# A change to a kernel

A Trainium2 kernel in Tile. Each change is traced through the code before it is run; then its result is given, and at the end why.

## The inputs

From the reference program:

~~~python
D_MODEL = 1024
BATCH = 1
SEQ = 1024
DEPTH = 1
MEM_TOKENS = 256
S5_WIDTH = D_MODEL // 4
S5_GROUP_CH = 16
S5_GROUPS = S5_WIDTH // S5_GROUP_CH
S5_STATE = 64
S5_MAX_RE = -1e-4
S5_DT_MIN = 1e-3
S5_DT_MAX = 1e-1
MLA_HEADS = 8
MLA_NOPE_DIM = 64
MLA_ROPE_DIM = 32
MLA_QK_DIM = MLA_NOPE_DIM + MLA_ROPE_DIM
MLA_V_DIM = 64
MLA_Q_RANK = D_MODEL // 4
MLA_KV_RANK = D_MODEL // 4
ROPE_THETA = 10000.0
Q_BLOCK = 128
XATTN_HEADS = 4
XATTN_HEAD_DIM = D_MODEL // XATTN_HEADS
MLP_HIDDEN = 4 * D_MODEL
LN_EPS = 1e-5
RMS_EPS = 1e-6
NEG_INF = -1e30
POS_OFFSET_MAX = 4096
DN_ALPHA = (2.0 * DEPTH) ** 0.25
DN_BETA = (8.0 * DEPTH) ** -0.25
IN_S5 = S5_WIDTH
IN_Q = MLA_Q_RANK
IN_KV = MLA_KV_RANK
IN_KR = MLA_ROPE_DIM
IN_GATE = 2 * D_MODEL
IN_WIDTH = IN_S5 + IN_Q + IN_KV + IN_KR + IN_GATE
kernel_name = "hybrid_s5_mla_gated_deepnorm_layer"
_first_inputs = setup_inputs
_narrow_inputs = setup_inputs
~~~

The reference program's inputs, by name, type and shape:

~~~text
x: float32 [1, 1024, 1024]
mem: float32 [1, 256, 1024]
positions: int32 [1, 1024]
ln_in_g: float32 [1024]
ln_in_b: float32 [1024]
w_in: float32 [1, 1024, 2848]
s5_lam_re: float32 [1, 16, 64]
s5_lam_im: float32 [1, 16, 64]
s5_log_dt: float32 [1, 16]
s5_b_re: float32 [1, 16, 64, 16]
s5_b_im: float32 [1, 16, 64, 16]
s5_c_re: float32 [1, 16, 16, 64]
s5_c_im: float32 [1, 16, 16, 64]
s5_d: float32 [1, 256]
w_glu: float32 [1, 256, 2048]
q_norm_g: float32 [1, 256]
w_uq: float32 [1, 256, 768]
kv_norm_g: float32 [1, 256]
w_ukv: float32 [1, 256, 1024]
w_oa: float32 [1, 512, 1024]
w_o: float32 [1, 1024, 1024]
ln1_g: float32 [1, 1024]
ln1_b: float32 [1, 1024]
w_xq: float32 [1, 1024, 1024]
w_xk: float32 [1, 1024, 1024]
w_xv: float32 [1, 1024, 1024]
w_xo: float32 [1, 1024, 1024]
ln2_g: float32 [1, 1024]
ln2_b: float32 [1, 1024]
w_up: float32 [1, 1024, 4096]
w_down: float32 [1, 4096, 1024]
ln3_g: float32 [1, 1024]
ln3_b: float32 [1, 1024]
~~~

## The kernel

This version passes the check below. Parts that the changes do not touch are left out, as marked.

~~~python
import itertools
import math
from contextlib import ExitStack
import numpy as np
import concourse.bass as bass
import concourse.tile as tile
from concourse import mybir
F32 = mybir.dt.float32
FR = mybir.dt.float32r
BF = mybir.dt.bfloat16
I32 = mybir.dt.int32
AF = mybir.ActivationFunctionType
ALU = mybir.AluOpType
AX = mybir.AxisListType
T = 1024
D = 1024
NT = 8
G, PST, H = 16, 64, 16
ALPHA = 2.0 ** 0.25
LN_EPS = 1e-5
RMS_EPS = 1e-6
C_ID, C_DELTA, C_INV = 0, 128, 144
C_W = 160
S_LR, S_LI, S_DT, S_D, S_BR, S_BI, S_CR, S_CI = 0, 8, 16, 24, 40, 168, 296, 424
# ... lines 25 to 32 left out
class ByK:
    def __init__(self, slots):
        self.s = slots
    def get(self, k, t0, n):
        return self.s[k][0][:, t0:t0 + n], self.s[k][1][:, t0:t0 + n]
class ByHalf:
    def __init__(self, halves):
        self.s = halves
    def get(self, k, t0, n):
        h, l = self.s[t0 // 512][k // 2]
        o = (k % 2) * 512 + t0 % 512
        return h[:, o:o + n], l[:, o:o + n]
# ... lines 45 to 54 stand in the diff
SUMP = ((4, 1),) * 6
class K:
    def __init__(self, tc, ctx, a):
        self.tc, self.nc, self.a = tc, tc.nc, a
        self.cst = ctx.enter_context(tc.tile_pool(name="sc", bufs=1)).tile([128, C_W], F32, name="cst")
        self.pool = ctx.enter_context(tc.tile_pool(name="sb", bufs=1))
        self.sp = ctx.enter_context(tc.tile_pool(name="sp", bufs=1))
        self.ps = ctx.enter_context(tc.tile_pool(name="ps", bufs=1, space=bass.MemoryType.PSUM))
# ... lines 63 to 68 left out
    def slot(self, tag="a"):
        return self.pool.tile([128, 1024], F32, tag=tag, bufs=self.NB[tag], name=self.nm("s" + tag))
# ... lines 71 to 75 left out
    def bank(self):
        return self.ps.tile([128, 512], F32, tag="ps1", bufs=self.NB["ps1"], name=self.nm("b"))
    def bank2(self):
        return self.ps.tile([128, 1024], F32, tag="ps2", bufs=self.NB["ps2"], name=self.nm("bb"))
    def split_w(self, src, cols=1024, tag="w"):
        nc = self.nc
        if cols <= 512:
            z = self.slot(tag)
            hi, lo = z[:, 0:512], z[:, 512:1024]
        else:
            hi, lo = self.slot(tag), self.slot(tag)
        raw = self.slot(self.rawtag)
        self.last_dma = nc.sync.dma_start(raw[:, :cols], src)
        nc.scalar.copy(hi[:, :cols].bitcast(FR), raw[:, :cols])
        self.nsw += 1
        (nc.vector if self.rawtag == "a" and self.nsw % SWV == 0 else nc.gpsimd).tensor_sub(lo[:, :cols].bitcast(FR), raw[:, :cols], hi[:, :cols])
        return hi, lo
    def set_plan(self, plan):
        self.plan, self.pos, self.ready = plan, 0, {}
    def w(self, key, ahead=2):
        want = [i for i, e in enumerate(self.plan) if e and e[0] == key][0] + ahead
        while self.pos < len(self.plan) and self.pos <= want:
            e = self.plan[self.pos]
            if e is None:
                if key in self.ready:
                    break
            elif e[0] not in self.ready:
                src = e[1]
                if len(src.shape) == 3:
                    src = src.rearrange("p k n -> p (k n)")
                self.ready[e[0]] = self.split_w(src, e[2])
            self.pos += 1
        return self.ready.pop(key)
    def mm3(self, out, A, B, start, stop):
        mm = self.nc.tensor.matmul
        mm(out, A[0].bitcast(FR), B[0].bitcast(FR), start=start, stop=False)
        mm(out, A[0].bitcast(FR), B[1].bitcast(FR), start=False, stop=False)
        mm(out, A[1].bitcast(FR), B[0].bitcast(FR), start=False, stop=stop)
    nrs = 0
    def rsqrt(self, v, n):
        nc = self.nc
        self.nrs += 1
        if self.nrs in RSA:
# ... lines 119 to 124 left out
            nc.vector.scalar_tensor_tensor(y, t, 1.5, y, op0=ALU.add, op1=ALU.mult)
# ... lines 126 to 130 left out
        nc.vector.tensor_scalar(yi, yi, -1, 0x5F3759DF, op0=ALU.mult, op1=ALU.add)
        for _ in range(3):
            nc.vector.tensor_mul(t, y, y)
            nc.vector.scalar_tensor_tensor(t, t, -0.5, v, op0=ALU.mult, op1=ALU.mult)
            nc.vector.scalar_tensor_tensor(y, t, 1.5, y, op0=ALU.add, op1=ALU.mult)
# ... lines 136 to 140 left out
    def ln_stats(self, tiles, apply=True, sts=None, act=0):
        nc = self.nc
        n = len(tiles)
        mv = self.small([128, 8, 2], tag="mv", bufs=4)
        for i, x in enumerate(tiles):
# ... lines 146 to 159 left out
    def ln_tile(self, x, st, act, c=None):
        nc = self.nc
        V, A = nc.vector, nc.scalar
        c = self.small([128, 8], tag="lt", bufs=8) if c is None else c
# ... lines 164 to 166 left out
        V.tensor_scalar(v, v, LN_EPS, None, op0=ALU.add)
# ... lines 168 to 170 left out
        V.tensor_scalar(u, u, v, -3.0, op0=ALU.mult, op1=ALU.add)
# ... lines 172 to 177 left out
    def to_feature(self, tiles, ks, scale, bias, dst, spill=None):
        nc = self.nc
        for k in ks:
            b = self.bank()
            for j, x in enumerate(tiles):
                nc.tensor.transpose(b[:, j * 128:(j + 1) * 128], x[:, k * 128:(k + 1) * 128], self.ident)
            hi, lo = dst(k)
            t = t2 = self.half()
            if len(hi.shape) == 3:
                b, t = (z.rearrange("p (s c) -> p s c", s=4) for z in (b, t))
            sc, bi = scale[:, k:k + 1], None if bias is None else bias[:, k:k + 1]
            for z in (hi.bitcast(FR), t):
                if z is t and k % 2:
                    nc.vector.tensor_scalar(z, b, sc, 0.0 if bi is None else bi, op0=ALU.mult, op1=ALU.add)
                elif bi is None:
# ... lines 193 to 195 left out
            (nc.gpsimd if k % 3 == 2 else nc.vector).tensor_sub(lo.bitcast(FR), t, hi)
            if spill:
                nc.sync.dma_start(spill(k), t2)
    def ln_T(self, tiles, voff, dst, spill=None):
        self.to_feature(tiles, range(8), self.vec[:, voff:voff + 8], self.vec[:, voff + 8:voff + 16], dst, spill)
    def ln_half(self, tiles, voff):
        sl = [(self.slot(), self.slot()) for _ in range(4)]
        def dst(k):
            o = (k % 2) * 512
# ... lines 205 to 233 stand in the diff
        def load(nh):
            return [self.w((wname, kp, nh)) for kp in kps]
        def one(t, nh, W):
            b = self.bank()
            for i, kp in enumerate(kps):
                for j in range(2):
                    w = (W[i][0][:, j * 512:(j + 1) * 512], W[i][1][:, j * 512:(j + 1) * 512])
# ... lines 241 to 243 left out
        if whole:
            W = [load(0), load(1)]
            for t in range(NT):
                one(t, 0, W[0])
                one(t, 1, W[1])
        else:
            for nh in range(2):
                W = load(nh)
                for t in range(NT):
                    one(t, nh, W)
    def ln_quarters(self, tiles, voff):
        nc, sl = self.nc, [self.slot() for _ in range(4)]
        sc, bi = self.vec[:, voff:voff + 8], self.vec[:, voff + 8:voff + 16]
        for k in range(8):
            if k % 2 == 0:
                b2 = self.bank2()
            b = b2[:, (k % 2) * 512:(k % 2 + 1) * 512]
            for j, x in enumerate(tiles):
                nc.tensor.transpose(b[:, j * 128:(j + 1) * 128], x[:, k * 128:(k + 1) * 128], self.ident)
            z = sl[k // 2][:, (k % 2) * 512:(k % 2 + 1) * 512]
            if k % 4 < LNV:
                nc.vector.tensor_scalar(z, b, sc[:, k:k + 1], bi[:, k:k + 1], op0=ALU.mult, op1=ALU.add)
# ... lines 266 to 268 left out
    def load_q(self, views, tag):
        r = []
        for v in views:
            t = self.slot(tag)
            self.last_dma = self.nc.sync.dma_start(t, v)
            r.append(t)
        return r
    def op_split(self, tag, x, y=None, op=None, cfg=((6, 1), (99, 0))):
        nc = self.nc
        V, A, GP = nc.vector, nc.scalar, nc.gpsimd
# ... lines 279 to 286 stand in the diff
                P.append(self.bank2())
                A.copy(P[c], x[c])
            for c in range(2):
                self.nsum += 1
                T.append(P[c] if self.nsum % cfg[1][0] < cfg[1][1] else self.tpool.tile([128, 1024], F32, tag="t2", bufs=3, name=self.nm("t")))
                V.tensor_tensor(T[c], P[c], y[c], op=op)
            for c in range(2):
                A.copy(H[c][0].bitcast(FR), T[c])
            for c in range(2):
                (V if T[c] is P[c] else GP).tensor_sub(H[c][1].bitcast(FR), T[c], H[c][0])
# ... lines 297 to 305 stand in the diff
           "4": (("22",), ("21", "-", "11"), (("11", 1), ("21", 1))),
# ... lines 307 to 313 stand in the diff
                M[ab][k] = M[ab][k]()
            return M[ab][k]
        def load(m):
            for ab, sp in zip("AB", self.STR[m]):
                for k in sp[::2]:
                    if getattr(M[ab][k], "dma", False):
                        q(ab, k)
        def prep(m, sides="AB"):
            for ab, sp, tag in zip("AB", self.STR[m], (tagA, tagB)):
                if ab not in sides or (m, ab) in st:
# ... lines 324 to 330 stand in the diff
                o = self.bank()
                for k in range(4):
                    self.mm3(o, tuple(z[:, i * 128:(i + 1) * 128] for z in a[k]), b[k], k == 0, k == 3)
                for c, plus in self.STR[m][2]:
                    evac(c, ALU.add if plus else ALU.subtract, i, o)
        return [(lambda m=m: load(m), lambda *s, m=m: prep(m, *s), lambda m=m: run(m)) for m in order]
    def chain(self, prods):
        n = len(prods)
        for i in range(-2, n):
            for d, j in ((2, 0), (1, 1), (0, 2)):
                if 0 <= i + d < n:
                    prods[i + d][j]()
                    if j:
                        yield i if j == 2 else -1
    def exp_small(self, x, n, tmp):
        nc = self.nc
        V = nc.vector
        k, r, p, e = tmp
        V.tensor_scalar(x, x, -175.0, 100.0, op0=ALU.max, op1=ALU.min)
        V.tensor_scalar(k, x, 1.4426950408889634, 12582912.0, op0=ALU.mult, op1=ALU.add)
        V.tensor_scalar(k, k, 12582912.0, None, op0=ALU.subtract)
        V.scalar_tensor_tensor(r, k, -0.693359375, x, op0=ALU.mult, op1=ALU.add)
        V.scalar_tensor_tensor(r, k, 2.12194440e-4, r, op0=ALU.mult, op1=ALU.add)
        V.tensor_scalar(p, r, 1.0 / 5040, 1.0 / 720, op0=ALU.mult, op1=ALU.add)
        for c in (1.0 / 120, 1.0 / 24, 1.0 / 6, 0.5, 1.0):
            V.tensor_mul(p, p, r)
            V.tensor_scalar(p, p, c, None, op0=ALU.add)
        V.tensor_mul(p, p, r)
        V.tensor_scalar(p, p, 1.0, None, op0=ALU.add)
        V.tensor_scalar(e, k, 0.5, 12582912.0, op0=ALU.mult, op1=ALU.add)
        V.tensor_scalar(e, e, 12582912.0, None, op0=ALU.subtract)
        V.tensor_sub(k, k, e)
        for z in (e, k):
            V.tensor_scalar(z, z, 127.0, 8388608.0, op0=ALU.add, op1=ALU.mult)
# ... lines 365 to 368 left out
    def sincos(self, s, c, x, tmp):
        V = self.nc.vector
        q, p, m = tmp
        V.tensor_scalar(q, x, INV2PI, 12582912.0, op0=ALU.mult, op1=ALU.add)
        V.tensor_scalar(q, q, 12582912.0, None, op0=ALU.subtract)
        for c0 in PIO2:
            V.scalar_tensor_tensor(x, q, -c0, x, op0=ALU.mult, op1=ALU.add)
        V.tensor_scalar(m, q, 0.25, 12582912.0, op0=ALU.mult, op1=ALU.add)
        V.tensor_scalar(m, m, 12582912.0, None, op0=ALU.subtract)
# ... lines 378 to 380 left out
        for k0 in (8.3333293858894632e-3, -1.66666666416265236e-1):
# ... lines 382 to 384 left out
        V.scalar_tensor_tensor(s, p, 1.0, x, op0=ALU.add, op1=ALU.mult)
        V.tensor_scalar(p, m, 2.44331571e-5, -1.38873162e-3, op0=ALU.mult, op1=ALU.add)
        for k0 in (4.16666456e-2, -0.5):
# ... lines 388 to 390 left out
        V.tensor_scalar(c, p, 1.0, None, op0=ALU.add)
        V.tensor_scalar(p, q, -1.0, None, op0=ALU.mult)
        V.tensor_tensor(p, p, q, op=ALU.max)
        V.tensor_scalar(m, p, -1.0, 2.0, op0=ALU.mult, op1=ALU.add)
        V.tensor_mul(q, q, m)
        V.tensor_scalar(m, m, 1.0, None, op0=ALU.subtract)
# ... lines 397 to 409 left out
def body(tc, ctx, a, dbg=None):
    k_ = K(tc, ctx, a)
    nc = tc.nc
    halves = tc.tile_pool(name="th", bufs=1)
    k_.tpool = halves.__enter__()
    V, A, PE, GP = nc.vector, nc.scalar, nc.tensor, nc.gpsimd
# ... lines 416 to 419 left out
    for t in range(4):
        x = k_.slot("x")
        nc.sync.dma_start(x, xt[t])
        X.append(x)
    vec = k_.small([128, V_W])
    nc.sync.dma_start(vec, a["vec"])
    k_.vec = vec
    ident = cst[:, C_ID:C_ID + 128]
    k_.ident = ident
# ... lines 429 to 433 left out
    plan += [(("gs", m), a["w_gs"][m], 1024) for m in range(8)]
# ... lines 435 to 446 left out
    h0 = ByK([(k_.slot(), k_.slot()) for _ in range(8)])
# ... lines 448 to 451 left out
    for hf in range(2):
        if hf == 1:
            X = []
            for t in range(4, 8):
                x = k_.slot("x")
                nc.sync.dma_start(x, xt[t])
                X.append(x)
        for t in range(4):
            k_.ln_tile(X[t], k_.bn_half(X[t], 1, k_.bn_half(X[t], 0)), t % 2, lt0[:, 4 * hf + t, :])
        if hf == 0:
            for kp in range(4):
                Wc.append(k_.w(("c", kp), 0))
        k_.ln_T(X, V_LNIN, lambda k: h0.get(k, hf * 512, 512),
                lambda k: d_h0[k // 2, hf, :, (k % 2) * 512:(k % 2 + 1) * 512])
    Wu = []
# ... lines 467 to 486 stand in the diff
                A.activation(junk[:, i * 256:(i + 1) * 256], tl[t][:, i * 256:(i + 1) * 256], AF.Square,
                             accum_out=sq[:, 2 * t + i:2 * t + i + 1])
        V.tensor_scalar(sq, sq, 1.0 / 256, RMS_EPS, op0=ALU.mult, op1=ALU.add)
        y = k_.rsqrt(sq, 8)
# ... lines 491 to 497 stand in the diff
            z.rearrange("p (c s) -> p s c", s=8)[:, 4 * hf:4 * hf + 4, :] for z in cT.get(k, 0, 1024)))
    ct0 = c_gemm(0)
    s5 = k_.slot()
    nc.sync.dma_start(s5[:, 0:S_W], a["s5"])
    off = [S_W]
    def s5t(n):
        o = off[0]
        off[0] += 8 * n
        return s5[:, o:o + 8 * n].rearrange("p (a b) -> p a b", b=8)
# ... lines 507 to 517 left out
    lr, li, dt = s5[:, S_LR:S_LR + 8], s5[:, S_LI:S_LI + 8], s5[:, S_DT:S_DT + 8]
# ... lines 519 to 550 left out
                apr[:, n:n + 1, :].broadcast_to([128, n, 8]), api[:, n:n + 1, :].broadcast_to([128, n, 8]), tp[:, 0:n, :])
    def v3(off):
        return s5[:, off:off + 128].rearrange("p (g h) -> p g h", h=16)
    br, bi, cr, ci = v3(S_BR), v3(S_BI), v3(S_CR), v3(S_CI)
    bbt = tmp
# ... lines 556 to 570 stand in the diff
            c = (k % 3) * 288
            wv = (w[0][:, c:c + 288], w[1][:, c:c + 288])
            k_.mm3(b[:, 0:288], h0.get(k, s * 128, 128), wv, k == 0, k == 7)
        for q in range(2):
            A.copy(Uc[q].rearrange("p (g s h) -> p g s h", s=8, h=16)[:, :, 7 - s, :],
                   b[:, q * 128:(q + 1) * 128].rearrange("p (g h) -> p g h", h=16))
        V.tensor_copy(krw[:, s, :], b[:, 256:288])
    Or, Oi, Gr, Gi = (k_.slot("x") for _ in range(4))
    t4 = k_.slot().rearrange("p (g s h) -> p g s h", s=8, h=16)
    w4 = lambda z: z.rearrange("p (g s h) -> p g s h", s=8, h=16)
    def pw(z, lo):
        return z[:, lo:lo + 8, :].rearrange("p w g -> p g w").unsqueeze(3).broadcast_to([128, 8, 8, 16])
    def bh(z):
        return z.unsqueeze(2).broadcast_to([128, 8, 8, 16])
    g4r, g4i, o4r, o4i = w4(Gr), w4(Gi), w4(Or), w4(Oi)
    V.tensor_mul(g4r, pw(apr, 0), bh(bbr))
    V.tensor_mul(t4, pw(api, 0), bh(bbi))
    V.tensor_sub(g4r, g4r, t4)
    V.tensor_mul(g4i, pw(apr, 0), bh(bbi))
    V.tensor_mul(t4, pw(api, 0), bh(bbr))
    V.tensor_add(g4i, g4i, t4)
    V.tensor_mul(o4r, pw(apr, 1), bh(cr))
    V.tensor_mul(t4, pw(api, 1), bh(ci))
    V.tensor_sub(o4r, o4r, t4)
    V.tensor_mul(o4i, pw(apr, 1), bh(ci))
    V.tensor_mul(t4, pw(api, 1), bh(cr))
    V.scalar_tensor_tensor(o4i, o4i, -1.0, t4, op0=ALU.mult, op1=ALU.subtract)
    nci = bt_
    V.tensor_scalar(nci, ci, -1.0, None, op0=ALU.mult)
# ... lines 600 to 615 stand in the diff
            b = k_.bank()
            for j in range(4):
                gp = 4 * q + j
                PE.transpose(b[:, j * 128:(j + 1) * 128], src_[:, gp * 128:(gp + 1) * 128], ident)
            A.copy(dst_[:, q * 512:(q + 1) * 512], b)
    Ug = [k_.slot("x"), k_.slot("x")]
    for q in range(4):
        b = k_.bank()
        for j in range(4):
            g = 4 * q + j
            PE.transpose(b[:, j * 128:(j + 1) * 128], Uc[g // 8][:, (g % 8) * 128:(g % 8 + 1) * 128], ident)
# ... lines 627 to 638 stand in the diff
                    cst[:, C_DELTA:C_DELTA + 16].unsqueeze(1).broadcast_to([128, 16, 16]), op=ALU.mult)
    par = lambda z, two: z[:, 0:256].rearrange("p (a two h) -> p two a h", two=2, h=16)[:, two]
    for two in range(2):
        V.tensor_tensor(par(Ko, two), kb[two][:, 0:128].rearrange("p (a h) -> p a h", h=16), par(dd, two), op=ALU.add)
    Tt = [k_.slot(), k_.slot()]
    for z in Tt:
        GP.memset(z, 0.0)
    for t in range(8):
        n = 16 * (t + 1)
        for q in range(2):
            nc.sync.dma_start(Tt[q][128 - n:128, t * 128:(t + 1) * 128], Ko[0:n, q * 128:(q + 1) * 128])
    shp = [128, 8, 2, 16]
    cs, sn = (z[:, 128:256].rearrange("p (s f) -> p s f", f=16).unsqueeze(2).broadcast_to(shp) for z in (cos_t, sin_t))
    kt = k_.half()
    kta, ktb = (kt[:, i * 256:(i + 1) * 256].rearrange("p (s a f) -> p s a f", s=8, a=2) for i in range(2))
    kx = krw.rearrange("p s (a f) -> p s a f", a=2)
    V.tensor_tensor(kta, kx, cs, op=ALU.mult)
    V.tensor_tensor(ktb, kx, sn, op=ALU.mult)
# ... lines 657 to 659 left out
    for q in range(2):
        b = k_.bank()
        for j in range(4):
            PE.transpose(b[0:96, j * 128:(j + 1) * 128], krs[:, 4 * q + j, :], ident)
        bv = b[64:96].rearrange("p (s c) -> p s c", s=4)
        hv, lv = (krT.rearrange("p (c s) -> p s c", s=8)[z:z + 32, 4 * q:4 * q + 4, :] for z in (64, 96))
        A.copy(hv.bitcast(FR), bv)
        V.tensor_sub(lv.bitcast(FR), bv, hv)
    Xr, Xi = k_.slot("x"), k_.slot("x")
    for (Xs, Gm) in ((Xr, Gmr), (Xi, Gmi)):
        x3 = Xs.rearrange("p (g c) -> p g c", c=128)
        V.memset(x3[:, :, 0:1], 0.0)
        for q in range(2):
            b = k_.bank()
            for j in range(4):
                gp = 4 * q + j
                for two in range(2):
                    PE.matmul(b[two * 64:two * 64 + 64, j * 128:(j + 1) * 128],
                              Gm[:, gp * 128 + two * 64:gp * 128 + two * 64 + 64], ug(2 * gp + two), start=True, stop=True)
            A.copy(x3[:, 4 * q:4 * q + 4, 1:128], b.rearrange("p (g c) -> p g c", c=128)[:, :, 0:127])
# ... lines 680 to 683 left out
        V.tensor_tensor(ts[0], ar, br_, op=ALU.mult)
        V.tensor_tensor(ts[1], ai, bi_, op=ALU.mult)
        V.tensor_tensor(ts[2], ar, bi_, op=ALU.mult)
        V.tensor_tensor(ts[3], ai, br_, op=ALU.mult)
# ... lines 688 to 719 left out
    s4 = [v4(z)[:, :, 0:15, 0:7] for z in sct]
    for (X_, y1, y2, op) in ((xr4, xr4, xi4, ALU.subtract), (xi4, xi4, xr4, ALU.add)):
        V.tensor_tensor(s4[0], pb(pr), eb(y1), op=ALU.mult)
        GP.tensor_tensor(s4[1], pb(pi), eb(y2), op=ALU.mult)
        V.tensor_tensor(s4[0], s4[0], s4[1], op=op)
# ... lines 725 to 728 left out
    for q in range(2):
        for two in range(2):
            b = k_.bank()
            r0 = two * 64
            for j in range(4):
                gp = 4 * q + j
                g = 2 * gp + two
                o = b[:, j * 128:(j + 1) * 128]
                PE.matmul(o, ug(g), Tt[q].rearrange("p (t g h) -> p g t h", t=8, h=16)[:, g % 8], start=True, stop=False)
                PE.matmul(o, Xr[r0:r0 + 64, gp * 128:(gp + 1) * 128], Or[r0:r0 + 64, gp * 128:(gp + 1) * 128], start=False, stop=False)
                PE.matmul(o, Xi[r0:r0 + 64, gp * 128:(gp + 1) * 128], Oi[r0:r0 + 64, gp * 128:(gp + 1) * 128], start=False, stop=True)
            A.activation(Yt[q].rearrange("p (t j two h) -> p two j t h", t=8, two=2, h=16)[:, two],
                         b.rearrange("p (g t h) -> p g t h", t=8, h=16), AF.Gelu)
    gs_gemm(7)
    yT = ByK([(k_.slot(), k_.slot()) for _ in range(2)])
    for q in range(2):
        y4 = Yt[q].rearrange("p (t n) -> p t n", t=8)
        for z in range(2):
            b = k_.bank()
            for j in range(4):
                PE.transpose(b[:, j * 128:(j + 1) * 128], y4[:, 4 * z + j], ident)
            hv, lv = (w[:, z * 512:(z + 1) * 512] for w in yT.s[q])
            A.copy(hv.bitcast(FR), b)
            V.tensor_sub(lv.bitcast(FR), b, hv)
    def glu_w(m):
        src = a["w_glu"][m].rearrange("p k n -> p (k n)") if len(a["w_glu"][m].shape) == 3 else a["w_glu"][m]
        raw, z = k_.half(), k_.slot()
        nc.sync.dma_start(raw, src)
        A.copy(z[:, 0:512].bitcast(FR), raw)
        (V if GLV else GP).tensor_sub(z[:, 512:1024].bitcast(FR), raw, z[:, 0:512])
        return z[:, 0:512], z[:, 512:1024]
    def glu(ms):
        W = {}
        ry = lambda k, h_: yT.get(k, h_ * 512, 512)
        for m in ms:
            if m < GL0:
                Wl = k_.w(("glu", m))
            else:
                Wl = W.pop(m) if m in W else glu_w(m)
            for hf in range(2):
                st = {}
                tb, tg = k_.half(), k_.half()
                nc.sync.dma_start(tg, d_gs[m, :, hf * 512:(hf + 1) * 512])
                if hf and GL0 <= m < 7:
                    W[m + 1] = glu_w(m + 1)
                k_.ws_gemm((Wl[0][:, 256:512], Wl[1][:, 256:512]), 2, ry, (hf,), lambda _, b: st.__setitem__("b", b))
                A.activation(tb, st["b"], AF.Tanh, scale=0.5)
                yield
                k_.ws_gemm((Wl[0][:, 0:256], Wl[1][:, 0:256]), 2, ry, (hf,), lambda _, b: st.__setitem__("a", b))
                V.scalar_tensor_tensor(tb, tb, 1.0, st["a"], op0=ALU.add, op1=ALU.mult)
                GP.tensor_mul(tb, tb, tg)
                nc.sync.dma_start(d_ms[m, :, hf * 512:(hf + 1) * 512], tb)
                yield
# ... lines 782 to 788 stand in the diff
    GLP = '110'
    GLH = -1
    for _ in glu(range(GL0)):
        pass
# ... lines 793 to 795 left out
    VV = [k_.slot() for _ in range(4)]
    Q = [[k_.slot() for _ in range(4)] for _ in range(2)]
    for z in (cos_t, sin_t):
        V.tensor_scalar(z[:, 0:128], z[:, 0:128], SC, None, op0=ALU.mult)
    def v_gemm(h4):
        Wv = Wvs[h4]
        for t in range(8):
            b = k_.bank()
            for k in range(2):
                k_.mm3(b[:, 0:256], cT.get(2 + k, t * 128, 128),
# ... lines 806 to 808 left out
            A.copy(vv[:, :, 0, :].bitcast(FR), bv)
            V.tensor_sub(vv[:, :, 1, :].bitcast(FR), bv, vv[:, :, 0, :])
    def q_gemm(h4):
        Wq = k_.w(("q", h4))
        for t in range(8):
            b = k_.bank()
            for k in range(2):
                k_.mm3(b[:, 0:384], cT.get(k, t * 128, 128),
# ... lines 817 to 819 left out
            A.mul(qv[:, :, 0:64], bv[:, :, 0:64], SC)
# ... lines 821 to 831 left out
    def k_gemm(pair):
# ... lines 833 to 837 left out
        def epik(hf, b):
            for p in range(2):
                hi, lo = (z[0:64, hf * 512:(hf + 1) * 512] for z in kT[2 * pair + p])
# ... lines 841 to 845 left out
    def q_prep(h):
        qTs[h] = (k_.slot(), k_.slot())
        for g in range(2):
# ... lines 849 to 853 left out
            hi, lo = (z[0:96, g * 512:(g + 1) * 512] for z in qTs[h])
# ... lines 855 to 877 left out
    def scores(h):
        Ps[h, 0], Ps[h, 1] = [], []
        for step in SORD:
            if step < 4:
                score_tile(h, 4 + step, k_.bank2(), k_.slot("x"))
            else:
                s2, pt = k_.bank2(), k_.slot("raw")
# ... lines 885 to 887 left out
    def values(h, g, tag):
        P = Ps.pop((h, g))
# ... lines 890 to 895 left out
        def turn(kt):
            c0 = max(0, kt - 4 * g) * 128
# ... lines 898 to 900 left out
            PT = k_.slot(tag)
            hi, lo = PT[:, c0:512], PT[:, 512 + c0:1024]
# ... lines 903 to 911 left out
        for i, kt in enumerate(kts):
# ... lines 913 to 915 left out
            c0 = max(0, kt - 4 * g) * 128
# ... lines 917 to 920 left out
        PE.matmul(po, vals(0), PTs[0][1], start=False, stop=True)
# ... lines 922 to 926 left out
        hi, lo = (z[rr, :].rearrange("p (s c) -> p s c", s=8)[:, :, g * 64:(g + 1) * 64] for z in oT[-1])
        os = o[rr, :].rearrange("p (s c) -> p s c", s=8)
        GP.tensor_scalar(hi.bitcast(FR), os, 1.0, 1.0, op0=ALU.mult, op1=ALU.mult)
# ... lines 930 to 945 left out
    def drain(*gens, fill=None):
        gens = [x for x in gens if x]
        while gens:
            if fill is not None:
                rnd[0] += 1
                for _ in range(int(GLP[rnd[0] % len(GLP)])):
                    next(fill, 0)
            for x in list(gens):
                for _ in range(RAT[x is gens[-1]] if len(gens) > 1 else 1):
                    if next(x, "end") == "end" and x in gens:
                        gens.remove(x)
    drain(front(0), fill=glu1_ if GLH < 0 else None)
    for h in range(8):
# ... lines 959 to 961 left out
        drain(nxt, both(h), fill=glu1_ if h >= GLH else None)
        if h == GLE:
            for _ in glu1_:
                pass
# ... lines 966 to 969 left out
    for _ in glu_:
        pass
# ... lines 972 to 974 left out
    GAO = '2435176'
    hx = {0: [None] * 4, 1: [None] * 4}
    HO = {"2": ((0, 0), (0, 2), (1, 0), (1, 2)), "5": ((1, 2), (1, 0), (0, 0), (0, 2)), "4": ((0, 0), (0, 2), (1, 0), (1, 2)),
          "3": ((1, 0), (1, 2), (0, 0), (0, 2))}[GAO[0]]
    def load_h(qs):
        for hf, kp in qs:
            for i in range(2):
                z = hx[hf][kp + i] = k_.slot("x")
                k_.last_dma = nc.sync.dma_start(z, d_h0[kp + i, hf])
    LH = 1
    ctx.enter_context(tc.issue_after(getattr(gate, "ins", gate)))
    def wq(name, kp, nh, tag="a"):
        def f():
            if name == "w_ga" and tag == "raw" and GAO[0] != "2":
# ... lines 989 to 994 left out
    XOO = '3657142'
    JN = 2
    NB_ = 0
    DNL = '5317426'
# ... lines 999 to 1005 stand in the diff
    def evac_dn(q, op, i, b):
        v = R[4 * (int(q[0]) - 1) + i][:, (int(q[1]) - 1) * 512:int(q[1]) * 512]
        V.tensor_tensor(v, v, b, op=op)
    def evac_ln():
        left, sts = {}, {}
        def evac(q, op, i, b):
            evac_dn(q, op, i, b)
            t = 4 * (int(q[0]) - 1) + i
            left[q, i] = left.get((q, i), {"11": 4, "22": 4, "12": 2, "21": 2}[q]) - 1
            if not left[q, i]:
                new = t not in sts
                sts[t] = k_.bn_half(R[t], int(q[1]) - 1, sts.get(t))
                if not new:
                    k_.ln_tile(R[t], sts[t], t % 2)
        return evac
    def quarters(name, u=0):
        return {f"{i + 1}{j + 1}": wq(name, 4 * u + 2 * i, j, "raw" if i and j else "a") for i in range(2) for j in range(2)}
    R = []
    gb0 = []
    def reload(t):
        if not gb0:
            gb0.extend(k_.res_rows(0, "a"))
        x = k_.slot("x")
        nc.sync.dma_start(x, xt[t])
        if t % RLD:
            V.scalar_tensor_tensor(x, x, mv0[:, t:t + 1], gb0[0], op0=ALU.subtract, op1=ALU.mult)
            V.scalar_tensor_tensor(x, x, rs0[:, t:t + 1], gb0[1], op0=ALU.mult, op1=ALU.add)
        else:
            A.activation(x, x, AF.Identity, scale=rs0[:, t:t + 1], bias=nm0[:, t:t + 1])
            GP.tensor_mul(x, x, gb0[0])
            GP.tensor_add(x, x, gb0[1])
# ... lines 1037 to 1043 stand in the diff
            if n == 1 and i % 2 == 0:
# ... lines 1045 to 1051 stand in the diff
            if last and i % 2 and n == {"11": 4, "22": 4, "12": 2, "21": 2}[q]:
                last(z)
        return evac
    def upq(name, u=0):
        return {f"{i + 1}{j + 1}": wq(name, 2 * j, 2 * u + i, "raw" if i and j else "a") for i in range(2) for j in range(2)}
# ... lines 1057 to 1063 stand in the diff
    with tc.issue_after(k_.last_dma.ins):
        load_h(HO[:LH])
    next(ga_)
    with tc.issue_after(k_.last_dma.ins):
        load_h(HO[LH:])
    for i in ga_:
        pass
    mg = {f"{i}{j}": ga[f"{j}{i}"] for j in (1, 2) for i in (1, 2)}
    o_ = k_.chain(k_.strassen(mg, quarters("w_o"), evac_ln(), order=WOO, cfg=(NLO[1], SUMP[1])))
    for m in range(8):
        W = k_.w(("oa", m))
        ms = k_.slot("w")
        nc.sync.dma_start(ms, d_ms[m])
        def epi(hf, b):
            z = mg[f"{hf + 1}{m // 4 + 1}"][m % 4 // 2][:, (m % 2) * 512:(m % 2 + 1) * 512]
            V.tensor_mul(z, b, z)
            (V if hf else GP).tensor_add(z, z, ms[:, hf * 512:(hf + 1) * 512])
        k_.ws_gemm(W, 4, lambda k, hf: oT.get(k, hf * 512, 512), (0, 1), epi)
        reload(m)
        if m == 6:
            next(o_)
    def ln_q(h, hf, voff):
        h[hf] = k_.ln_quarters(R[4 * hf:4 * hf + 4], voff)
    def norm_between(o_, n, voff, nxt, h, first):
        for j in range(n):
            if j == n - EARLY:
                first[0]()
                first[1]("A")
            next(o_)
        ln_q(h, 0, voff)
        for j in range(JN):
            next(nxt)
        for _ in o_:
            pass
        ln_q(h, 1, voff)
    k_.rawtag = "a"
    mT, xk, xv = [], [], []
    def mem_T():
        M = [k_.slot("raw") for _ in range(2)]
        for i in range(2):
            nc.sync.dma_start(M[i], a["mem"][i * 128:(i + 1) * 128, :])
        mT.extend((k_.slot(), k_.slot()) for _ in range(2))
        for k2 in range(4):
            b = k_.bank()
            for j in range(2):
                for i in range(2):
                    c = (2 * k2 + j) * 128
                    PE.transpose(b[:, j * 256 + i * 128:j * 256 + (i + 1) * 128], M[i][:, c:c + 128], ident)
            hi, lo = (z[:, (k2 % 2) * 512:(k2 % 2 + 1) * 512] for z in mT[k2 // 2])
            A.copy(hi.bitcast(FR), b)
            V.tensor_sub(lo.bitcast(FR), b, hi)
    mk = lambda k: tuple(z[:, (k % 4) * 256:(k % 4 + 1) * 256] for z in mT[k // 4])
    def xk_gemm(hd):
        if hd % 2 == 0:
            xk.append((k_.slot(), k_.slot()))
        for m in (2 * hd, 2 * hd + 1):
            W = k_.w(("xk", m))
            b = k_.bank()
            for k in range(8):
                k_.mm3(b[:, 0:256], tuple(z[:, k * 128:(k + 1) * 128] for z in W), mk(k), k == 0, k == 7)
            hi, lo = (z[:, (m % 4) * 256:(m % 4 + 1) * 256] for z in xk[m // 4])
            A.copy(hi.bitcast(FR), b[:, 0:256])
            V.tensor_sub(lo.bitcast(FR), b[:, 0:256], hi)
    def xv_gemm(nh):
        if not xv:
            xv.extend((k_.slot(), k_.slot()) for _ in range(2))
        bs = [k_.bank2(), k_.bank2()] if XVB else [k_.bank(), k_.bank()]
        for kp in range(4):
            W = k_.w(("xv", kp, nh))
            for i in range(2):
                for j in range(2):
                    k = 2 * kp + j
                    k_.mm3(bs[i][:, 0:512], tuple(z[:, i * 128:(i + 1) * 128] for z in mk(k)),
                           tuple(z[:, j * 512:(j + 1) * 512] for z in W), k == 0, k == 7)
        for i in range(2):
# ... lines 1139 to 1155 stand in the diff
    def q_split(hf, hd):
        x = xq[f"{hd // 2 + 1}{hf + 1}"][hd % 2]
        hi, lo = k_.slot(), k_.slot()
        A.mul(hi.bitcast(FR), x, XS)
        V.scalar_tensor_tensor(lo.bitcast(FR), x, XS, hi, op0=ALU.mult, op1=ALU.subtract)
        return hi, lo
    def xscores(hd, q):
        P = k_.slot()
        for j2 in range(2):
            b = k_.bank2()
            for j in range(2):
                for d in range(2):
                    m = 2 * hd + d
# ... lines 1169 to 1174 left out
            for j in range(2):
                pv = P[:, (2 * j2 + j) * 256:(2 * j2 + j + 1) * 256]
                A.activation(pv, bv[:, j, :], AF.Exp, bias=st[:, 1, j:j + 1], accum_out=st[:, 2, j:j + 1])
            V.reciprocal(st[:, 3, :], st[:, 2, :])
            for j in range(2):
# ... lines 1180 to 1186 stand in the diff
            for j in range(4):
                PE.transpose(b[:, j * 128:(j + 1) * 128], P[:, j * 256 + kt * 128:j * 256 + (kt + 1) * 128], ident)
            z = k_.slot()
# ... lines 1190 to 1195 stand in the diff
                c = hd * 256 + d * 128
# ... lines 1197 to 1204 stand in the diff
        if z == "k":
            xk_gemm(n)
        elif z == "v":
            xv_gemm(n)
        elif z == "c":
# ... lines 1210 to 1220 stand in the diff
        else:
            A.activation(z, z, AF.Relu)
            A.activation(z, z, AF.Square)
    sts, left = {}, {}
    def evac_out(q, op, i, b):
        evac_dn(q, op, i, b)
        t = 4 * (int(q[0]) - 1) + i
        left[q, i] = left.get((q, i), {"11": 4, "22": 4, "12": 2, "21": 2}[q]) - 1
        if not left[q, i]:
            new = t not in sts
            sts[t] = k_.bn_half(R[t], int(q[1]) - 1, sts.get(t))
# ... lines 1232 to 1235 left out
    def ln3(ts_, sts=None):
        mv, y = k_.ln_stats([R[t] for t in ts_], False, sts)
        nm = k_.small([128, 8], tag="lnm", bufs=4)
        for i, t in enumerate(ts_):
            cut, parts = CUT[t], []
            if cut:
                z = R[t][:, 0:cut]
                parts.append((0, cut))
                V.scalar_tensor_tensor(nm[:, i:i + 1], mv[:, i, 0:1], -1.0, y[:, i:i + 1], op0=ALU.mult, op1=ALU.mult)
                A.activation(z, z, AF.Identity, scale=y[:, i:i + 1], bias=nm[:, i:i + 1])
                GP.tensor_mul(z, z, gb[0][:, 0:cut])
                GP.tensor_add(z, z, gb[1][:, 0:cut])
            if cut < 1024:
                z = R[t][:, cut:]
                parts.append((cut, 1024))
                V.scalar_tensor_tensor(z, z, mv[:, i, 0:1], gb[0][:, cut:], op0=ALU.subtract, op1=ALU.mult)
                V.scalar_tensor_tensor(z, z, y[:, i:i + 1], gb[1][:, cut:], op0=ALU.mult, op1=ALU.add)
            if t < SPL:
                parts = [(0, 1024)]
            for c0, c1 in parts:
                nc.sync.dma_start(ot[t][:, c0:c1], R[t][:, c0:c1])
    prods, h2 = [], {}
    for u in range(4):
        C = {}
        prods += k_.strassen(upq("w_up", u), hquart(h2), evac_sum(C, sq_relu), order=UPO if u else UP0, cfg=(NLO[4 + (u > 0)], SUMP[4 + (u > 0)]))
        prods += k_.strassen({"11": (lambda C=C: C["11"]), "12": (lambda C=C: C["21"]),
                              "21": (lambda C=C: C["12"]), "22": (lambda C=C: C["22"])},
                             quarters("w_dn", u), evac_dn if u < 3 else evac_out, order=DNO if u < 3 else DNL, cfg=(NLO[5], SUMP[5]))
    SPL = 7
    ot = a["out"].rearrange("(c s) d -> s c d", s=8)
    CUT = (1024,1024,1024,512,0,400,0,320)
    LG = ((0,1),(2,3),(4,),(5,),(6,),(7,))
    ch = k_.chain(prods)
# ... lines 1269 to 1276 stand in the diff
                t = k_.slot()
                nc.sync.dma_start(t, a["lnrow"][6 + j:7 + j, :].broadcast_to([128, 1024]))
                gb.append(t)
def pack(inp):
# ... lines 1281 to 1304 left out
    o["s5"] = c(np.concatenate([
# ... lines 1306 to 1346 left out
~~~

## The check

Each version is built for the chip and then run in the instruction-level simulator with its race detector on. The run must end, and the outputs must be finite and agree with the reference within bounds. A version can fail by a data race, a semaphore race, a deadlock, NaN or inf, wrong values, a read of memory that it has not written, or a refusal by the build. The simulator fills memory that was never written with NaN and refuses most reads of bytes that still belong to an earlier tile. Tile gives a tile its slot at its first write; tiles of one tag take their slots in the order in which the code first writes them, while other ready work may be reordered; a deadlock over slots is found when the kernel is built.

## Change 1, to the kernel above

~~~diff
--- before.py
+++ after.py
@@ -45,10 +45,10 @@
 SWV = 100
 GL0 = 0
 RSA = (1,2,3,4,5,6,7,8,9,10,11,12,13,14,15,16)
-R0 = 3
 GT = 0
 RLD = 5
 GBL = 4
+RES = {1: 2, 2: 1, 5: 2, 6: 2, 7: 1}
 LNA = 1
 LNV = 2
 NLO = ((99, 0),) * 6
@@ -205,29 +205,33 @@
             return sl[k // 2][0][:, o:o + 512], sl[k // 2][1][:, o:o + 512]
         self.ln_T(tiles, voff, dst)
         return sl
-    def res_rows(self, i, tag="w"):
+    def res_rows(self, i, tag="w", scaled=True):
         nc, gb = self.nc, []
         for j in range(2):
             t = self.slot(tag)
             nc.sync.dma_start(t, self.a["lnrow"][2 * i + j:2 * i + j + 1, :].broadcast_to([128, 1024]))
-            nc.scalar.mul(t, t, ALPHA)
+            if scaled:
+                nc.scalar.mul(t, t, ALPHA)
             gb.append(t)
         return gb
     def residual(self, tiles, i):
         nc = self.nc
-        gb = self.res_rows(i, "a")
-        for n, x in enumerate(tiles):
-            nc.vector.tensor_mul(x, x, gb[0])
-            (nc.vector if n % 2 else nc.gpsimd).tensor_add(x, x, gb[1])
-            if n % 2:
-                yield
-    def ws_gemm(self, W, KT, rhs, halves, epi):
+        gb = self.res_rows(i, "a", False)
+        for x in tiles:
+            p = self.bank2()
+            nc.scalar.copy(p, x)
+            nc.vector.scalar_tensor_tensor(p, p, ALPHA, gb[0], op0=ALU.mult, op1=ALU.mult)
+            nc.vector.scalar_tensor_tensor(x, gb[1], ALPHA, p, op0=ALU.mult, op1=ALU.add)
+            yield
+    def ws_gemm(self, W, KT, rhs, halves, epi, fill=None):
         hi, lo = W
         for hf in halves:
             b = self.bank()
             for k in range(KT):
                 w = (hi[:, k * 128:(k + 1) * 128], lo[:, k * 128:(k + 1) * 128])
                 self.mm3(b, w, rhs(k, hf), k == 0, k == KT - 1)
+                if fill:
+                    next(fill, 0)
             epi(hf, b)
     def accumulate(self, acc, lhs, wname, kps, whole=False):
         nc = self.nc
@@ -279,8 +283,13 @@
         H = [(self.slot(tag), self.slot(tag)) for _ in range(2)]
         if y is None:
             for c in range(2):
-                A.copy(H[c][0].bitcast(FR), x[c])
-                self.lo(H[c][1], x[c], H[c][0], cfg[0])
+                self.nlo += 1
+                z = x[c]
+                if self.nlo % cfg[0][0] < cfg[0][1]:
+                    z = self.bank2()
+                    A.copy(z, x[c])
+                A.copy(H[c][0].bitcast(FR), z)
+                (GP if z is x[c] else V).tensor_sub(H[c][1].bitcast(FR), z, H[c][0])
         else:
             P, T = [], []
             for c in range(2):
@@ -297,9 +306,6 @@
         return [tuple(z[:, j * 512:(j + 1) * 512] for z in H[c]) for c in range(2) for j in range(2)]
     nlo = nsw = nsum = 0
     rawtag = "raw"
-    def lo(self, l, x, h, cfg):
-        self.nlo += 1
-        (self.nc.vector if self.nlo % cfg[0] < cfg[1] else self.nc.gpsimd).tensor_sub(l.bitcast(FR), x, h)
     STR = {"1": (("11", "+", "22"), ("11", "+", "22"), (("11", 1), ("22", 1))),
            "2": (("21", "+", "22"), ("11",), (("21", 1), ("22", 0))),
            "3": (("11",), ("12", "-", "22"), (("12", 1), ("22", 1))),
@@ -307,7 +313,7 @@
            "5": (("11", "+", "12"), ("22",), (("11", 0), ("12", 1))),
            "6": (("21", "-", "11"), ("11", "+", "12"), (("22", 1),)),
            "7": (("12", "-", "22"), ("21", "+", "22"), (("11", 1),))}
-    def strassen(self, A, B, evac, order="3524176", tagA="a", tagB="w", cfg=((6, 1), (99, 0)), first=None):
+    def strassen(self, A, B, evac, order="3524176", tagA="a", tagB="w", cfg=((6, 1), (99, 0)), first=None, fsum=None):
         M, st = {"A": dict(A), "B": dict(B)}, {}
         def q(ab, k):
             if callable(M[ab][k]):
@@ -324,7 +330,7 @@
                     continue
                 x = [q(ab, k) for k in sp[::2]]
                 st[m, ab] = self.op_split(tag, *x, *[ALU.add if z == "+" else ALU.subtract for z in sp[1::2]],
-                                          cfg=(first or cfg[0], cfg[1]) if m == order[0] else cfg)
+                                          cfg=(first or cfg[0], fsum or cfg[1]) if m == order[0] else cfg)
         def run(m):
             a, b = st.pop((m, "A")), st.pop((m, "B"))
             for i in range(4):
@@ -467,20 +473,22 @@
     for i in range(3):
         Wu.append(k_.w(("u", i), 0))
     cT = ByK([(k_.slot(), k_.slot()) for _ in range(4)])
-    def c_gemm(hf):
+    def c_gemm(hf, fill=()):
         ts_ = range(4)
         b2 = [k_.bank2(), k_.bank2()]
         bs = [b2[t // 2][:, (t % 2) * 512:(t % 2 + 1) * 512] for t in ts_]
         for k in range(8):
             w = Wc[k // 2]
             c = (k % 2) * 512
+            if k > 3 and fill:
+                fill.pop(0)()
             for t in ts_:
                 k_.mm3(bs[t], h0.get(k, (hf * 4 + t) * 128, 128), (w[0][:, c:c + 512], w[1][:, c:c + 512]), k == 0, k == 7)
         xs = [k_.slot("x"), k_.slot("x")]
         tl = [xs[t // 2][:, (t % 2) * 512:(t % 2 + 1) * 512] for t in ts_]
         sq = k_.small([128, 8], tag="rmss", bufs=2)
         for t in ts_:
-            (V.tensor_copy if t % 2 else A.copy)(tl[t], bs[t])
+            A.copy(tl[t], bs[t])
         for t in ts_:
             junk = k_.half()
             for i in range(2):
@@ -491,7 +499,10 @@
         for t in ts_:
             for i in range(2):
                 z = tl[t][:, i * 256:(i + 1) * 256]
-                V.tensor_scalar(z, z, y[:, 2 * t + i:2 * t + i + 1], None, op0=ALU.mult)
+                if i:
+                    V.tensor_scalar(z, z, y[:, 2 * t + i:2 * t + i + 1], None, op0=ALU.mult)
+                else:
+                    A.mul(z, z, y[:, 2 * t + i:2 * t + i + 1])
         return tl
     def c_T(hf, tl, ks):
         k_.to_feature(tl, ks, vec[:, V_QG:V_QG + 4], None, lambda k: tuple(
@@ -556,15 +567,15 @@
     bbr, bbi, bt_ = (bbt[:, i * 128:(i + 1) * 128].rearrange("p (g h) -> p g h", h=16) for i in range(3))
     frb, fib = fr.unsqueeze(2).broadcast_to([128, 8, 16]), fi.unsqueeze(2).broadcast_to([128, 8, 16])
     k_.cmul(V, bbr, bbi, frb, fib, br, bi, bt_)
-    ct1 = c_gemm(1)
+    ct1 = c_gemm(1, [lambda k=k: c_T(0, ct0, (k,)) for k in range(4)])
     Uc = [k_.slot("x"), k_.slot("x")]
     krx = k_.slot("x")
     V.memset(krx[:, 0:768], 0.0)
     krs = krx[:, 0:768].rearrange("p (s d) -> p s d", d=96)
     krw = krx[:, 768:1024].rearrange("p (s d) -> p s d", d=32)
     for s in range(8):
-        if s < 4:
-            c_T(s // 2, (ct0, ct1)[s // 2], range(2 * (s % 2), 2 * (s % 2) + 2))
+        if 2 < s < 7:
+            c_T(1, ct1, (s - 3,))
         b = k_.bank()
         for k in range(8):
             w = Wu[k // 3]
@@ -600,16 +611,15 @@
     d_gs = k_.dr.tile([8, 128, 1024], F32, name="d_gs")
     d_ms = k_.dr.tile([8, 128, 1024], F32, name="d_ms")
     r0_ = lambda k, hf: h0.get(k, hf * 512, 512)
-    def gs_gemm(m):
+    def gs_gemm(m, fill=None):
         def epi(hf, b):
             t = k_.half()
             A.activation(t, b, AF.Sigmoid)
             GP.tensor_scalar(t, t, 0.5, 1.0, op0=ALU.mult, op1=ALU.mult)
             nc.sync.dma_start(d_gs[m, :, hf * 512:(hf + 1) * 512], t)
-        k_.ws_gemm(k_.w(("gs", m)), 8, r0_, (0, 1), epi)
+        k_.ws_gemm(k_.w(("gs", m)), 8, r0_, (0, 1), epi, fill)
     gs_gemm(0)
     gs_gemm(1)
-    gs_gemm(2)
     Gmr, Gmi = k_.slot(), k_.slot()
     for (src_, dst_) in ((Gr, Gmr), (Gi, Gmi)):
         for q in range(2):
@@ -627,12 +637,18 @@
         A.copy(Ug[q // 2][:, (q % 2) * 512:(q % 2 + 1) * 512], b)
     ug = lambda g: Ug[g // 8][:, (g % 8) * 128:(g % 8 + 1) * 128]
     kb = [k_.bank(), k_.bank()]
-    for g in range(G):
-        two, gp = g % 2, g // 2
-        r0 = two * 64
-        o = kb[two][:, gp * 16:(gp + 1) * 16]
-        PE.matmul(o, Gr[r0:r0 + 64, gp * 128:(gp + 1) * 128], cr[r0:r0 + 64, gp, :], start=True, stop=False)
-        PE.matmul(o, Gi[r0:r0 + 64, gp * 128:(gp + 1) * 128], nci[r0:r0 + 64, gp, :], start=False, stop=True)
+    def k_blocks():
+        for g in range(G):
+            two, gp = g % 2, g // 2
+            r0 = two * 64
+            o = kb[two][:, gp * 16:(gp + 1) * 16]
+            PE.matmul(o, Gr[r0:r0 + 64, gp * 128:(gp + 1) * 128], cr[r0:r0 + 64, gp, :], start=True, stop=False)
+            PE.matmul(o, Gi[r0:r0 + 64, gp * 128:(gp + 1) * 128], nci[r0:r0 + 64, gp, :], start=False, stop=True)
+            yield
+    kb_ = k_blocks()
+    gs_gemm(2, kb_)
+    for _ in kb_:
+        pass
     Ko = k_.half()
     dd = k_.half()
     V.tensor_tensor(dd[:, 0:256].rearrange("p (g h) -> p g h", h=16), s5[:, S_D:S_D + 16].unsqueeze(2).broadcast_to([128, 16, 16]),
@@ -782,7 +798,7 @@
     GLE = 6
     PT7 = 'aa'
     GG = 5
-    NL1 = (99, 0)
+    NL1 = (1, 1)
     GLK = 4
     GLD = 0
     GLV = 0
@@ -999,7 +1015,7 @@
     UP0 = '2435716'
     XQO = '2435716'
     EARLY = 3
-    XVB = 1
+    XVB = 0
     RELU = 1
     UPO = '2435716'
     DNO = '5324176'
@@ -1037,7 +1053,7 @@
         R.append(x)
     def hquart(h):
         return {f"{i + 1}{j + 1}": (lambda i=i, j=j: h[j][2 * i:2 * i + 2]) for i in range(2) for j in range(2)}
-    def evac_sum(C, last=None):
+    def evac_sum(C, last=None, v=False):
         seen = {}
         def evac(q, op, i, b):
             n = seen[q, i] = seen.get((q, i), 0) + 1
@@ -1045,7 +1061,9 @@
                 C.setdefault(q, []).append(k_.slot())
             z = C[q][i // 2]
             s_ = slice((i % 2) * 512, (i % 2 + 1) * 512)
-            if n == 1:
+            if n == 1 and v and i % 2:
+                V.tensor_scalar(z[:, s_], b, 1.0 if op == ALU.add else -1.0, None, op0=ALU.mult)
+            elif n == 1:
                 A.mul(z[:, s_], b, 1.0 if op == ALU.add else -1.0)
             else:
                 V.tensor_tensor(z[:, s_], z[:, s_], b, op=op)
@@ -1057,7 +1075,9 @@
     halves.__exit__(None, None, None)
     k_.tpool = ctx.enter_context(tc.tile_pool(name="tf", bufs=1))
     ga = {}
-    ga_ = k_.strassen(upq("w_ga"), hquart(hx), evac_sum(ga, lambda z: A.activation(z, z, AF.Sigmoid)), order=GAO, cfg=(NLO[0], SUMP[0]), first=NL1)
+    gaw = upq("w_ga")
+    gaw["22"] = gaw["22"]()
+    ga_ = k_.strassen(gaw, hquart(hx), evac_sum(ga, lambda z: A.activation(z, z, AF.Sigmoid), True), order=GAO, cfg=(NLO[0], SUMP[0]), first=NL1, fsum=(1, 1))
     for i in range(2):
         ga_[i][0]()
     ga_ = k_.chain(ga_)
@@ -1139,17 +1159,15 @@
             hi, lo = (z[:, nh * 512:(nh + 1) * 512] for z in xv[i])
             A.copy(hi.bitcast(FR), bs[i][:, 0:512])
             V.tensor_sub(lo.bitcast(FR), bs[i][:, 0:512], hi)
-    STEPS = "k0 s0 k1 s1 r0 v0 o0 r0 o1 s2 k2 r0 s3 o2 r0 k3 s4 v1 c0 o3 o4 s5 s6 c0 c0 o5 c0 s7 c0 o6 o7"
-    steps = [(z[0], int(z[1])) for z in STEPS.split()]
-    RL = 'r' in STEPS
+    STEPS = ("k0 s0 k1 s1 t0 r0 v0 r0 t1 o0 s2 r0 k2 o1 c0 r0 t2 s3 r0 o2 s4 r0 k3 t3 r0 o3 t4 v1 r0 s5 c0 o4 s6 "
+             "c0 t5 o5 c0 t6 s7 o6 c0 t7 o7").split()
+    steps = [(z[0], int(z[1])) for z in STEPS]
     xq, h1 = {}, {}
     xqp = k_.strassen(upq("w_xq"), hquart(h1), evac_sum(xq), order=XQO, cfg=(NLO[2], SUMP[2]))
     xq_ = k_.chain(xqp)
     norm_between(o_, 13 - 1 - NB_, V_LN1, xq_, h1, xqp[0])
     res = k_.residual(R, 1)
     for i in xq_:
-        if i >= 0 and not RL:
-            next(res, 0)
         if i == 5:
             mem_T()
     XS = 256 ** -0.5
@@ -1180,7 +1198,7 @@
                 pv = P[:, (2 * j2 + j) * 256:(2 * j2 + j + 1) * 256]
                 GP.tensor_scalar(pv, pv, st[:, 3, j:j + 1], 1.0, op0=ALU.mult, op1=ALU.mult)
         return P
-    def xvalues(hd, P, dst):
+    def xturn(P):
         PT = []
         for kt in range(2):
             b = k_.bank()
@@ -1190,6 +1208,8 @@
             A.copy(z[:, 0:512].bitcast(FR), b)
             V.tensor_sub(z[:, 512:1024].bitcast(FR), b, z[:, 0:512])
             PT.append((z[:, 0:512], z[:, 512:1024]))
+        return PT
+    def xvalues(hd, PT, dst):
         for d in range(2):
             b = k_.bank()
             for kt in range(2):
@@ -1197,8 +1217,9 @@
                 k_.mm3(b, tuple(z[:, c:c + 128] for z in xv[kt]), PT[kt], kt == 0, kt == 1)
             (V.tensor_copy if d else A.copy)(dst[:, d * 512:(d + 1) * 512], b)
     xu = [(hf, 2 * p + d) for p in range(2) for hf in range(2) for d in range(2)]
-    ox = {f"{i}{j}": [k_.slot(), k_.slot()] for i in (1, 2) for j in (1, 2)}
-    xo_ = k_.chain(k_.strassen(ox, quarters("w_xo"), evac_ln(), order=XOO, cfg=(NLO[3], SUMP[3])))
+    ox = {}
+    oxq = {f"{i}{j}": (lambda i=i, j=j: ox[f"{i}{j}"]) for i in (1, 2) for j in (1, 2)}
+    xo_ = k_.chain(k_.strassen(oxq, quarters("w_xo"), evac_ln(), order=XOO, cfg=(NLO[3], SUMP[3])))
     Pq = {}
     XC = sum(z == "c" for z, n in steps)
     for z, n in steps:
@@ -1210,11 +1231,15 @@
             next(xo_)
         elif z == "s":
             Pq[n] = xscores(xu[n][1], q_split(*xu[n]))
+        elif z == "t":
+            Pq[n] = xturn(Pq[n])
         elif z == "r":
             next(res, 0)
         else:
             hf, hd = xu[n]
-            xvalues(hd, Pq.pop(n), ox[f"{hf + 1}{hd // 2 + 1}"][hd % 2])
+            q = ox.setdefault(f"{hf + 1}{hd // 2 + 1}", [])
+            q.append(k_.slot())
+            xvalues(hd, Pq.pop(n), q[hd % 2])
     def sq_relu(z):
         if RELU:
             V.scalar_tensor_tensor(z, z, 0.0, z, op0=ALU.max, op1=ALU.mult)
@@ -1269,8 +1294,8 @@
     norm_between(xo_, 13 - XC - NB_, V_LN2, ch, h2, prods[0])
     res = k_.residual(R, 2)
     for i in ch:
-        if i >= R0:
-            next(res, 0)
+        for _ in range(RES.get(i, 0)):
+            next(res)
         if i == len(prods) - GBL:
             gb = []
             for j in range(2):
~~~

### Trace

1. The diff in order.
- Constants: `R0` goes, `RES` comes.
- `res_rows` gains `scaled`; `residual` goes through a `bank2` tile (tag ps2) and yields once per tile.
- `ws_gemm` gains `fill`.
- `op_split`, single operand: an optional copy through ps2 replaces `lo`.
- `strassen` gains `fsum`.
- `c_gemm`: `fill`, ScalarE copies and ScalarE scaling; `c_T` calls move.
- `gs_gemm(2)` is interleaved with `k_blocks` (tag ps1).
- `NL1`, `XVB` change; `evac_sum` gains `v`; `gaw["22"]` is loaded early (tag raw).
- `STEPS` is rewritten with `t` steps; `xvalues` is split into `xturn` and `xvalues`; `ox` slots are made lazily.
- The last loop uses `RES`.

2. Residual arithmetic. p = x, then p = (p·ALPHA)·gb0, then x = gb1·ALPHA + p. This equals the old ALPHA-scaled rows. Each VectorE instruction has one PSUM input (p) and one SBUF row, and the PSUM output is fp32. The skill's PSUM page allows both, and the operands are legal.

3. Does each `R` tile get its residual before a product adds to it? In the first use there are eight `r0` entries, the eighth just after `v1`. The chain yields prep 3, prep 6, run 3, prep 5, run 6 for the five `c0`. Run 3 is the third `c0`, after `s6`, so all eight tiles are done. In the last loop `RES` sums to 2+1+2+2+1 = 8, so the bare `next(res)` never runs dry. Tile 7 comes after yield 7, which is after the run of product 7. That product is "5" and touches "11" and "12", rows 0 to 3 only. Product 8 ("3") touches "22", later. The order holds.

4. `c_gemm(1, ...)`: k = 4..7 pop four closures, `c_T(0, ct0, (k,))` for k = 0..3; `ct0` exists. `c_T(1, ct1, (s-3,))` for s = 3..6 gives k = 0..3. All eight parts are written once. `A.mul` with a [128,1] scale is a legal per-partition operand.

5. `k_blocks` gives 16 items and `gs_gemm(2, kb_)` makes 2·8 = 16 `next` calls, each running one; the drain loop ends it. Inside a block the start and stop pair is adjacent in its own bank. `b` plus both `kb` tiles need three ps1 tiles at once. `NB["ps1"]` is on a left-out line, so this stays open without a guess.

6. `gaw["22"]` becomes a list, and `callable` then skips it. `fsum or cfg[1]` with (1, 1): n % 1 = 0 < 1, so T stays in P. The single-operand path with z in PSUM has VectorE subtract (GP only if z is x[c]), so GpSimd does not touch PSUM. `evac_sum`'s new VectorE write covers the same half of z as before.

7. Are the `ox` quarters present when read? xu: n=0,1 go to "11"; 2,3 to "21"; 4,5 to "12"; 6,7 to "22". The first `c0` (prep 3, A side "11") follows o1. The second (prep 6, "21","11") follows o3. The fourth (prep 5, "11","12") follows o5. Every name exists, and each `t` precedes its `o`. xk and xv are in time: k2 before s4, k3 before s5, v1 before o4.

8. The first `c0` has moved far forward, to before `t2`, where mT and the residual rows are still live. Does tag "a" have room? Live "a" slots just before that `c0` (s0, s1, s2, o0, o1 done):
- xq: 8 minus 3 = 5
- mT: 4, read until k3 and v1
- xk: 4 (k0 and k2)
- xv: 4
- gb of `residual`: 2, read until the eighth `r0`
- ox "11": 2
- P of s2: 1

That is 22.

9. The `c0` runs `load` of products "3" and "6", then `prep` of "3". `quarters` gives "12" and "11" tag "a", two slots each, and "22" tag raw: +4. `op_split` for the A side allocates `H`, 2·2 slots of tag "a": +4. This makes 30. H lives until run 3, which is the third `c0`. Quarter "12" lives until prep 6, the second `c0`, and "11" longer.

10. Next is `t2`. `xturn` writes a first z, then a second; P of s2 is read by the kt = 1 transposes, so it is live until the second is filled. Demand is 32. Then `s3` adds hi and lo to the 31 left, frees one xq slot and writes P: 33.

11. Can tag "a" have 32 slots? `NB` is unseen, but the other tags bound it. R holds 8 "x" slots. Tag "w" likely has 8, since `chain` preps product j+1 before run j and each B side holds 4. Quarter "22" holds 2 raw. `t2` in `tpool` has bufs=3. That is 21 slots of 4096 bytes per partition, 86016 bytes. 32 "a" slots are 131072. The sum is 217088 bytes, against about 208 KiB = 212992 usable (the Trainium skill's SBUF page: 224 less 16 of scratch). cst, vec and the small tiles come on top. So "a" is at most 30, and 32 do not exist.

12. Did the old order ask for as much? The first `c0` stood after v1 and all residuals: xq 3, xk 4, xv 4, P 2, ox 3 = 16, plus 8 = 24. Its later peak, at s7 after the fourth `c0`, is 30: 28 held, +2 for hi and lo, −1 xq, +1 P. The xq product phase also reaches 30 (h1 8, sums 8, H 8, quarters 6). That fits a size of 30, and the new order exceeds it.

13. Can other ready work free a slot? H and quarter "12" wait for run 3 and prep 6. Prep 6 needs ox "21", whose "a" slots are first written after t2's. mT waits for v1, whose weights pass through raw "a" slots (`rawtag = "a"`), also later in tag order unless prefetched. gb waits for the eighth `r0`. Its ps2 tiles stand behind those of s3 and s4, whose q_split needs "a" slots after t2. xq slots are freed only by those q_splits. P of s2 waits for t2 itself. The holders therefore wait on writes that stand behind the blocked one: a cycle.

14. One uncertainty: the `dma` mark set inside `wq` is left out. If `load` skipped "11", two fewer slots would be held at t2, demand would be 30 there and 31 at s3, still at or over the bound.

15. Weighing: values, operand rules and residual order close cleanly. The moved `c0` together with the prolonged gb and mT lifetimes asks for 32 to 33 "a" slots, where at most about 30 fit. The build is expected to find a slot deadlock around `t2`/`s3`; the three ps1 tiles of step 5 are a secondary risk of the same kind.

Verdict before the run: it deadlocks (chance of passing: 27 in 100).

### Result

The version deadlocked.

~~~text
DeadlockException: Deadlock detected!
Tile sraw1672_8806 (needed by I-8807, InstDMACopy from kernel.py::277) is waiting for a slot of tag 'raw' of pool 'sb' (bufs=2); all of that tag's slots are held by sraw1466_7811, sraw1467_7813.
Tile sa1488_7864 (needed by I-7866, InstTensorScalarPtr from kernel.py::1178) is waiting for a slot of tag 'a' of pool 'sb' (bufs=30); all of that tag's slots are held by sa1257_6707, sa1258_6709, sa1261_6739, sa1262_6741, sa1299_6915, sa1360_7206, sa1361_7207, sa1362_7208, sa1363_7209, sa1372_7294, sa1373_7295, sa1414_7546, sa1415_7548, sa1417_7554, sa1418_7555, sa1419_7556, sa1420_7557, sa1440_7656, sa1451_7722, sa1452_7723, sa1461_7790, sa1464_7807, sa1465_7809, sa1468_7815, sa1469_7817, sa1470_7819, sa1471_7820, sa1472_7821, sa1473_7822, sa1487_7863.
Tile bb1494_7908 (needed by I-7909, InstTensorCopy from kernel.py::222) is waiting for a slot of tag 'ps2' of pool 'ps' (bufs=2); all of that tag's slots are held by bb1490_7868, bb1492_7888.
If the tiles on a line above must be live at the same time, raise bufs= for their tag or give some of them another tag.
  line 1367, in kernel: with tile.TileContext(nc) as tc:
~~~

## Trying a fix

Steps 8 to 10 found it: `sa1488` is `lo` in `s3`'s `q_split`, facing 30 held "a" slots, eight from the first `c0`. That `c0` must follow `v1` and the eighth `r0`. `RES` starting at 1 similarly reaches 32 by count and moves to 3.

~~~diff
--- before.py
+++ after.py
@@ -49,5 +49,5 @@
 RLD = 5
 GBL = 4
-RES = {1: 2, 2: 1, 5: 2, 6: 2, 7: 1}
+RES = {3: 2, 4: 1, 5: 2, 6: 2, 7: 1}
 LNA = 1
 LNV = 2
@@ -1160,5 +1160,5 @@
             A.copy(hi.bitcast(FR), bs[i][:, 0:512])
             V.tensor_sub(lo.bitcast(FR), bs[i][:, 0:512], hi)
-    STEPS = ("k0 s0 k1 s1 t0 r0 v0 r0 t1 o0 s2 r0 k2 o1 c0 r0 t2 s3 r0 o2 s4 r0 k3 t3 r0 o3 t4 v1 r0 s5 c0 o4 s6 "
+    STEPS = ("k0 s0 k1 s1 t0 r0 v0 r0 t1 o0 s2 r0 k2 o1 r0 t2 s3 r0 o2 s4 r0 k3 t3 r0 o3 t4 v1 r0 c0 s5 c0 o4 s6 "
              "c0 t5 o5 c0 t6 s7 o6 c0 t7 o7").split()
     steps = [(z[0], int(z[1])) for z in STEPS]
~~~

After the last `r0`, 17 "a" slots are live; the moved `c0` makes 25, `s5` peaks at 27 and the next `c0` at 29. Five `c0` and eight `r0` remain. `RES` still sums to 8, with tiles 0 to 3 done before product 7 runs. The chief risk is `t6 s7`: 29 held plus two exceeds 30 unless `o6`'s matmuls run ahead and free `t6`'s pair, as `o2`'s seemingly did for `t2`. Chance of passing: 77 in 100.

The patched version passed the check.

The pass confirms that moving the first `c0` behind `v1` ends the deadlock and cures the fault; nothing was run on a chip. "must follow `v1` and the eighth `r0`" is too strong: after `o3` 20 are live, so eight more make 28 of 30. The counts before the run are two too high. `xu` gives heads 0 and 1 to units 0 to 3, so the first `xk` pair is last read by `s3`. The figures 17, 25, 27 and 29 should be 15, 23, 25 and 27, and `t6 s7` asks for 29, so it does not need `o6` to run ahead. The `RES` hunk, untested alone, is not shown necessary. Given up: `w_xo` preparation overlapping `t2` to `v1`, and residuals starting at yield 1.

## Why change 1 failed

The rule is Tile's: a tile gets its slot at its first write, in code order within its tag, and, when all of that tag's slots are held, waits until a holder is finished. Before the change the first `c0` stood behind `v1` and the residuals, so its eight long-lived slots came when `mT` and `gb` were already released. The change put it ahead of both releases, which themselves stood behind `s3`.

On a chip. The build stops while the instructions are being ordered, so no program exists and nothing reaches a chip.

The trace in hindsight. The verdict was right. Steps 8, 9 and 13 decided it, and the message confirms step 11's "at most 30".

Step 10 is false: P "is live until the second is filled. Demand is 32", then "33". Both sets of transposes can go to `ps1` banks and free P before any z is written. By the ids, neither P nor `t2`'s tiles are held when the build stops; `o2`'s matmuls can likely read them ahead. The first unmet demand is 31, at `lo` of `s3`. Step 13's "P of s2 waits for t2 itself" falls with it, since `t2` had passed. So does step 15's "32 to 33", which repeats step 10's count, and so does step 14's "30 there and 31 at s3": with two fewer held, `lo` of `s3` would be the 29th slot.

Step 12 is false in its counts: it keeps "xk 4" after `s3`, when only the second pair is still needed. Its 16, 24 and 30 for the old order should be 14, 22 and 28. Its conclusion, that the old order fits and the new one does not, stands.

Held sa1468 and sa1469 settle step 14's doubt: "11" was loaded. Step 5's `ps1` doubt is settled too: the message does not name that tag, and the patched version keeps the interleaving and passes. Steps 5, 11, 12 and 14 leaned on unseen `NB` or `wq` lines.

To carry over. When a step that allocates long-lived product tiles moves earlier in an interleaved schedule, recount the live slots of its tag at every following step until those tiles are released. Check too whether a release that the count relies on waits for a tile, even of another tag, that stands behind the blocked step or is held by it.
